# A change to a kernel

A Trainium2 kernel in Tile. Each change is traced through the code before it is run; then its result is given, and at the end why.

## The inputs

From the reference program:

~~~python
D_MODEL = 1024
BATCH = 1
SEQ = 1024
DEPTH = 1
GRID_W = 64
CTX_LEN = 256
HEAD_DIM = 64
N_Q_HEADS = 8
N_KV_HEADS = 2
GROUP = N_Q_HEADS // N_KV_HEADS
WINDOW = 128
BLOCK = 128
ROPE_THETA = 10000.0
N_FOURIER_GROUPS = 4
FOURIER_GROUP_CH = 128
FOURIER_W = N_FOURIER_GROUPS * FOURIER_GROUP_CH
Q_W = N_Q_HEADS * HEAD_DIM
KV_W = N_KV_HEADS * HEAD_DIM
IN_W = Q_W + 2 * KV_W + FOURIER_W + 2 * D_MODEL
D_FF = 2816
CONV_WIDTH = 3
EPS = 1e-6
NEG = -1e30
kernel_name = "hybrid_swa_fnet_convffn_dit_block"
_drawn_inputs = setup_inputs
def setup_inputs(seed: int = 0) -> dict:
    key = jax.random.key(seed)
    ks = jax.random.split(key, 19)
    f32 = jnp.float32
    D = D_MODEL
    def nrm(k, shape, s):
        return jax.random.normal(k, shape, f32) * s
    return {
        'x': nrm(ks[0], (BATCH, SEQ, D), 1.0),
        'c': nrm(ks[1], (BATCH, D), 1.0),
        'ctx': nrm(ks[2], (BATCH, CTX_LEN, D), 1.0),
        'c_ctx': nrm(ks[3], (D,), 1.0),
        'w_mod': nrm(ks[4], (DEPTH, D, 6 * D), 0.5 * D ** -0.5),
        'b_mod': nrm(ks[5], (DEPTH, 6 * D), 0.01),
        'g_pre1': 1.0 + nrm(ks[6], (DEPTH, D), 0.05),
        'g_post1': 1.0 + nrm(ks[7], (DEPTH, D), 0.05),
        'g_pre2': 1.0 + nrm(ks[8], (DEPTH, D), 0.05),
        'g_post2': 1.0 + nrm(ks[9], (DEPTH, D), 0.05),
        'w_in': nrm(ks[10], (DEPTH, D, IN_W), D ** -0.5),
        'sink': nrm(ks[11], (DEPTH, N_Q_HEADS), 0.5),
        'w_pa': nrm(ks[12], (DEPTH, Q_W, D), Q_W ** -0.5),
        'w_pf': nrm(ks[13], (DEPTH, FOURIER_W, D), FOURIER_W ** -0.5),
        'w_out': nrm(ks[14], (DEPTH, D, D), D ** -0.5),
        'w_up': nrm(ks[15], (DEPTH, D, 2 * D_FF), D ** -0.5),
        'conv_w': nrm(ks[16], (DEPTH, CONV_WIDTH, D_FF), CONV_WIDTH ** -0.5),
        'conv_b': nrm(ks[17], (DEPTH, D_FF), 0.01),
        'w_down': nrm(ks[18], (DEPTH, D_FF, D), D_FF ** -0.5),
    }
def setup_inputs(seed=0):
    import zlib
    import numpy as np
    out = dict(_drawn_inputs(seed))
    spreads = {}
    factors = {'b_mod': 3.678,
     'g_pre1': 3.364,
     'g_post1': 3.702,
     'g_pre2': 2.998,
     'g_post2': 3.798,
     'sink': 64.0,
     'conv_b': 28.297}
    for name, (base, spread) in spreads.items():
        noise = np.random.default_rng([zlib.crc32(name.encode()), seed]).standard_normal(out[name].shape)
        drawn = base * np.exp(spread * noise) if base else spread * noise
        out[name] = __import__('jax').numpy.asarray(drawn.astype(out[name].dtype))
    for name, factor in factors.items():
        out[name] = (out[name] * factor).astype(out[name].dtype)
    return out
~~~

## The kernel

This version passes the check below. Parts that the changes do not touch are left out, as marked.

~~~python
import math
from contextlib import ExitStack
import numpy as np
import concourse.bass as bass
import concourse.tile as tile
from concourse import mybir
from concourse._compat import with_exitstack
F = mybir.dt.float32
R = mybir.dt.float32r
AF = mybir.ActivationFunctionType
ALU = mybir.AluOpType
AX = mybir.AxisListType
P = 128
D = 1024
S = 1024
L = 256
NT = S // P
KT = D // P
NH, NKV, HD, GRP = 8, 2, 64, 4
FF = 2816
NF = FF // P
EPS = 1e-6
SCALE = HD ** -0.5
Q0, K0, V0, F0, GA0, GF0 = 0, 512, 640, 768, 1280, 2304
NEG = -1e30
VC, VCC, VG1, VG2, VSH1, VSC1, VSH2, VSC2, VCB, VCW = 0, 8, 16, 24, 32, 40, 48, 56, 64, 86
VROWS = VCW + 3 * NF
def fbits(ap):
    return ap.bitcast(F)
@with_exitstack
def block_kernel(ctx: ExitStack, tc: tile.TileContext, t: dict, out: bass.AP, dbg: dict):
    nc = tc.nc
    PSUM = bass.MemoryType.PSUM
    def pool(name, bufs=1, side=None, space=None):
        kw = {}
        if side:
            kw["side"] = side
        if space:
            kw["space"] = space
        return tc.alloc_tile_pool(name=name, bufs=bufs, reuse_waits="tile", **kw) if space != bass.MemoryType.DRAM else tc.alloc_tile_pool(name=name, bufs=bufs, space=space)
# ... lines 41 to 43 left out
    def dscr(name, shape, dtype=F):
        return dram.tile(shape, dtype, tag=name, name=name)
    def s(name, dtype=F):
        return spool.tile([P, 512], dtype, tag="s", name=name, bufs=40)
    load = nc.sync.dma_start
    store = nc.sync.dma_start
    copy = nc.scalar.copy
    def tt(out, a, b, op, eng=None):
        return (eng or nc.vector).tensor_tensor(out=out, in0=a, in1=b, op=op)
    def add(out, a, b, eng=None):
        return tt(out, a, b, ALU.add, eng)
    def sub(out, a, b, eng=None):
        return tt(out, a, b, ALU.subtract, eng)
    def mul(out, a, b, eng=None):
        return tt(out, a, b, ALU.mult, eng)
    def split(hi, lo, src, hi_eng="act"):
        if hi_eng == "act":
            copy(hi, src)
        else:
            nc.vector.tensor_copy(hi, src)
        sub(lo, src, fbits(hi))
    def mm3(ps, a, b, start, stop):
        (ah, al), (bh, bl) = a, b
        nc.tensor.matmul(ps, ah, bh, start=start, stop=False, skip_group_check=True)
        nc.tensor.matmul(ps, ah, bl, start=False, stop=False, skip_group_check=True)
        nc.tensor.matmul(ps, al, bh, start=False, stop=stop, skip_group_check=True)
    ident = const.tile([P, P], F, name="ident")
    load(out=ident, in_=t["ident"])
    ones = const.tile([P, P], F, name="ones")
    nc.vector.memset(ones, 1.0)
    vec = const.tile([P, VROWS], F, name="vec")
    sv = const.tile([P, 16], F, name="sv")
    ax = const.tile([P, 2, KT], F, name="ax")
    sx = const.tile([P, 2, KT], F, name="sx")
    a2 = const.tile([P, KT], F, name="a2")
    s2 = const.tile([P, KT], F, name="s2")
# ... lines 80 to 87 left out
    def tiny(name, n, bufs=4, dtype=F):
        return small.tile([P, n], dtype, tag=f"ty{n}", name=name, bufs=bufs)
    def rstd_of(parts, name):
# ... lines 91 to 97 left out
        n1 = tiny(f"n1{name}", 1, 16)
        nc.vector.scalar_tensor_tensor(out=n1, in0=r, scalar=v, in1=r, op0=ALU.mult, op1=ALU.mult)
        nc.vector.tensor_scalar(out=n1, in0=n1, scalar1=-0.5, scalar2=1.5, op0=ALU.mult, op1=ALU.add)
        r2 = tiny(f"r2{name}", 1, 16)
        mul(r2, r, n1)
        return r2
    def transpose8(xn, psf, name):
        res = []
        for kh in range(2):
            pt = psf(f"pt{name}{kh}")
            for k in range(4):
                nc.tensor.transpose(pt[:, k * P:(k + 1) * P], xn[kh][:, k * P:(k + 1) * P], ident)
            res.append(pt)
        return res
    MOV = {"P1": "B11", "P2": "B21", "P3": "B22", "P4": "T4n", "P5": "T1", "P6": "T2", "P7": "T3"}
    OPS = ("B11", "B21", "T2", "T1", "T3", "T4n", "B22")
    def hb_tiles(hp, ops, n, ta="ha", tb="hb"):
        res = {}
        for o in ops:
            a = [hp.tile([P, 3, 512], R, tag=ta, name=f"{o}a{i}", bufs=n) for i in range(2)]
            b = [hp.tile([P, 1, 512], R, tag=tb, name=f"{o}b{i}", bufs=n) for i in range(2)]
            res[o] = list(zip(a, b))
        return res
    def hb_put(hb, o, c, src):
        src = src.rearrange("p (k n) -> p k n", k=4)
        for i, ks in ((0, slice(0, 3)), (1, slice(3, 4))):
            split(*(x[i][:, :, c * P:(c + 1) * P] for x in hb[o]), src[:, ks, :])
    def moving(hb):
        return {o: [[a[:, 0, :], a[:, 1, :], a[:, 2, :], b[:, 0, :]] for a, b in hb[o]] for o in hb}
    def hb_rest(hb, h, t2):
        for c in range(4):
            sub(t2[c], h[c, 1], t2[c], nc.gpsimd)
            hb_put(hb, "T4n", c, t2[c])
        for c in range(4):
            hb_put(hb, "B22", c, h[c + 4, 1])
    START = [(0, "P1"), (1, "P1"), (0, "P5"), (1, "P5"), (0, "P2"), (1, "P2"), (0, "P6"), (1, "P6"), (0, "P7"), (1, "P7"), (0, "P4"), (0, "P3")]
    STA = {"P1": "A11", "P2": "A12", "P3": "S4", "P4": "A22", "P5": "S1", "P6": "S2", "P7": "S3"}
    BANK = {"P1": "X", "P6": "X", "P7": "X", "P4": "X", "P5": "Y", "P3": "Y", "P2": "Z"}
    FIRST = {"P1", "P5", "P2"}
    def wino_items(n, start=()):
        items = list(start)
        for i in range(n + 1):
            for p in ("P1", "P2", "P4", "P3", "P6", "P5", "P7"):
                j = i - 1 if p in ("P4", "P3") else i
                if 0 <= j < n and (j, p) not in items:
                    items.append((j, p))
        return items
    def wino(pairs, items, psf, hooks):
        st = [dict() for _ in pairs]
        def do_load(j, keys=("A11", "A21", "A12", "A22")):
            ld, _, nm, _, nk = pairs[j]
            for k in keys:
                if k not in st[j]:
                    st[j][k] = s(f"{k}_{nm}")[:, :nk * P]
                    ld(k, st[j][k])
        def do_add(j, o):
# ... lines 154 to 156 left out
            if o == "S1":
                d[o] = s(f"{o}_{nm}")[:, :w]
                add(d[o], d["A21"], d["A22"], nc.gpsimd)
            elif o == "S3":
                d[o] = d["A21"]
                sub(d[o], d["A11"], d["A21"], nc.gpsimd)
            elif o == "S2":
                d[o] = d["A11"]
                sub(d[o], d["S1"], d["A11"], nc.gpsimd)
# ... lines 166 to 168 left out
        def do_conv(j, p):
            if p in st[j]:
                return
            nm, w = pairs[j][2], pairs[j][4] * P
            st[j][p] = (s(f"h{p}_{nm}", R)[:, :w], s(f"l{p}_{nm}", R)[:, :w])
            split(*st[j][p], st[j][STA[p]])
            rest(j)
        def rest(j):
            if "P1" in st[j] and "S3" in st[j]:
                do_add(j, "S2")
                if "P2" in st[j]:
                    do_add(j, "S4")
        def do_mm(j, p):
            d, (_, _, nm, hb, nk) = st[j], pairs[j]
            b = BANK[p]
            if p in FIRST:
                d[b] = psf(f"{b}_{nm}")
            hi, lo = d[p]
            bh, bl = hb[MOV[p]]
            for k in range(nk):
                mm3(d[b], (hi[:, k * P:(k + 1) * P], lo[:, k * P:(k + 1) * P]), (bh[k], bl[k]),
                    p in FIRST and k == 0, k == nk - 1)
        def do_evac(j, p):
            d, ev, nm = st[j], pairs[j][1], pairs[j][2]
            if p in ("P1", "P6", "P7"):
                d["s" + p] = s(f"sn{p}_{nm}")
                copy(d["s" + p], d["X"])
            q = {"P2": (11, "Z", "sP1"), "P3": (12, "Y", "sP6"), "P4": (21, "X", None), "P7": (22, "Y", "sP7")}.get(p)
            return ev(q[0], d[q[1]], d.get(q[2])) if q else None
# ... lines 198 to 200 left out
        def lead(k):
            for ahead, what in ((11, "l"), (5, "a"), (3, "c")):
                if 0 <= k + ahead < m:
                    j, p = items[k + ahead]
                    if what == "c":
                        do_conv(j, p)
                    elif j not in seen[what]:
                        seen[what].add(j)
                        if what == "l":
# ... lines 210 to 214 left out
        def main(k):
            do_mm(*items[k])
            with tc.high_priority(offset=300):
                post[k + 1] = do_evac(*items[k])
            if post.get(k):
                post[k]()
        def run(k0, k1):
            for k in range(k0, k1):
                for h in hooks.get(k, ()):
                    h()
                lead(k)
                if k >= 0:
                    main(k)
            if k1 == m and post.get(m):
                post[m]()
        def mm(k):
            do_mm(*items[k])
        def evac(k):
            post[k + 1] = do_evac(*items[k])
            if post.get(k):
                post[k]()
        return run, lead, main, do_load, do_conv, do_add, mm, evac
    psA = pool("psA", 1, space=PSUM)
    def ps(name):
        return psA.tile([P, 512], F, tag="ps", name=name, bufs=8)
    for r0 in range(0, VROWS, P):
        nr = min(P, VROWS - r0)
        vt = s(f"vt{r0}")
        load(out=vt[:nr, :P], in_=t["vecs"][r0:r0 + nr, :])
        pv = ps(f"pv{r0}")
        nc.tensor.transpose(pv[:, :nr], vt[:nr, :P], ident[:nr, :nr])
        copy(vec[:, r0:r0 + nr], pv[:, :nr])
    nc.scalar.activation(out=sv, in_=vec[:, VC:VC + 16], func=AF.Sigmoid)
    mul(sv, sv, vec[:, VC:VC + 16])
    hbp = pool("hb1", 1, side="right")
    hb = hb_tiles(hbp, ("B11", "T1"), 4, "ga", "gb")
    misc = pool("miscW", 1, side="left")
    x_in = t["x"]
    w_mod = t["w_mod"]
    hraw = {}
    def wm_load(k, c0):
        wm = misc.tile([P, 512], F, tag="wm", name=f"wm{c0}_{k}", bufs=6)
        load(out=wm, in_=w_mod[k * P:(k + 1) * P, c0:c0 + 512])
        return wm
    xs, wms = {}, {}
    junk = misc.tile([P, 512], F, tag="junk", name="junk")
    def x_load(tk):
        xs[tk] = [s(f"x{tk}{i}") for i in range(2)]
        for i in range(2):
            load(out=xs[tk][i], in_=x_in[tk * P:(tk + 1) * P, i * 512:(i + 1) * 512])
    def wm_stage(q):
        for w in range(2):
            for k2 in range(KT // 2):
                i = w * 4 + k2
                if i == 7 and q % 2:
                    a = misc.tile([P, 512], F, tag="wm", name=f"wm{q}", bufs=6)
                elif (q % 2 * 8 + i) % 3 == 0:
                    st_.append(hbp.tile([P, 3, 512], F, tag="ha", name=f"ws{q}{i}", bufs=10))
                    a = st_[-1][:, 0, :]
                else:
                    a = st_[-1][:, (q % 2 * 8 + i) % 3, :]
                wms[q, w, k2] = a.rearrange("p (k c) -> p k c", k=2)
                c0 = w * D + q * 256
                load(out=wms[q, w, k2], in_=w_mod[k2 * 256:(k2 + 1) * 256, c0:c0 + 256].rearrange("(k p) c -> p k c", p=P))
    st_ = []
    def x_square(tk):
        if tk % 2 == 0:
            xss[tk] = tiny(f"ss{tk}", 4, 16)
        ss = xss[tk - tk % 2]
        for i in range(2):
            nc.scalar.activation(out=junk, in_=xs[tk][i], func=AF.Square, accum_out=ss[:, tk % 2 * 2 + i:tk % 2 * 2 + i + 1])
    xss = {}
    def x_scale(tk):
        ss, nm = xss[tk], f"x{tk}"
        v = tiny(f"v{nm}", 2, 8)
        add(v, ss[:, 0:4:2], ss[:, 1:4:2])
        nc.vector.tensor_scalar(out=v, in0=v, scalar1=1.0 / D, scalar2=EPS, op0=ALU.mult, op1=ALU.add)
        sq = tiny(f"sq{nm}", 2, 8)
        nc.scalar.activation(out=sq, in_=v, func=AF.Sqrt)
        r = tiny(f"r{nm}", 2, 8)
        nc.vector.reciprocal(out=r, in_=sq)
        n1 = tiny(f"n1{nm}", 2, 8)
        mul(n1, r, r)
        mul(n1, n1, v)
        nc.vector.tensor_scalar(out=n1, in0=n1, scalar1=-0.5, scalar2=1.5, op0=ALU.mult, op1=ALU.add)
        r2 = tiny(f"r2{nm}", 2, 8)
        mul(r2, r, n1)
        for t_ in range(2):
            xt = xs[tk + t_]
            nc.vector.tensor_scalar_mul(xt[0], xt[0], r2[:, t_:t_ + 1])
            nc.gpsimd.tensor_scalar(out=xt[1], in0=xt[1], scalar1=r2[:, t_:t_ + 1], scalar2=1.0, op0=ALU.mult, op1=ALU.mult)
    def affine(out, src, kh, eng, ks):
        for k in ks:
            a, b = ax[:, 0, kh * 4 + k:kh * 4 + k + 1], sx[:, 0, kh * 4 + k:kh * 4 + k + 1]
            o, i = out[:, k * P:(k + 1) * P], src[:, k * P:(k + 1) * P]
            if eng is None:
                nc.scalar.activation(out=o, in_=i, func=AF.Identity, scale=a, bias=b)
            else:
                eng.tensor_scalar(out=o, in0=i, scalar1=a, scalar2=b, op0=ALU.mult, op1=ALU.add)
    def x_turn(tk):
        pt = transpose8(xs[tk], ps, f"x{tk}")
        hraw[tk, 1] = s(f"hr{tk}1")
        (nc.vector.tensor_copy if tk % 2 else copy)(hraw[tk, 1], pt[1])
        xs[tk] = pt[0]
    def x_first(tk, ks=range(4)):
        if ks[0] == 0:
            hraw[tk, 0] = s(f"hr{tk}0")
        affine(hraw[tk, 0], xs[tk], 0, nc.vector if tk % 2 else None, ks)
    def x_second(tk, ks, eng):
        affine(hraw[tk, 1], hraw[tk, 1], 1, eng, ks)
    modp = {}
    def mod_mm(q):
        acc = ps(f"ad{q}")
        for w in range(2):
            for k in range(KT):
                nc.tensor.matmul(acc[:2, w * 256:(w + 1) * 256], sv[:, k:16:8], wms[q, w, k // 2][:, k % 2, :],
                                 start=k == 0, stop=k == KT - 1)
        modp[q] = acc
    def mod_end(q):
        row = small.tile([2, 512], F, tag="row", name=f"row{q}", bufs=2)
        nc.vector.tensor_copy(row, modp[q][:2, :])
        pm = ps(f"pm{q}")
        for i in range(4):
            nc.tensor.transpose(pm[:, 2 * i:2 * i + 2], row[:, i * P:(i + 1) * P], ident[:2, :2])
        modp[q] = pm
        mod_vec(q, 0)
    def mod_vec(q, c):
        pm = modp[q]
        k0, ks = 2 * q, slice(2 * q, 2 * q + 2)
        add(sx[:, c, ks], pm[:, c:4:2], vec[:, VSH1 + k0:VSH1 + k0 + 2])
        add(ax[:, c, ks], pm[:, 4 + c:8:2], vec[:, VSC1 + k0:VSC1 + k0 + 2])
        nc.vector.scalar_tensor_tensor(out=ax[:, c, ks], in0=ax[:, c, ks], scalar=1.0, in1=vec[:, VG1 + k0:VG1 + k0 + 2],
                                       op0=ALU.add, op1=ALU.mult)
    w_in = t["w_in"]
    ropet = [[misc.tile([P, 512], F, tag=f"rope{i}{h}", name=f"rope{i}{h}") for h in range(2)] for i in range(2)]
    def rope_load():
        for i in range(2):
            for h in range(2):
                load(out=ropet[i][h], in_=t["rope"][i, :, h * 512:(h + 1) * 512])
    SWAP = [(i + 16) % 32 for i in range(32)]
    def w_quads(w, c1, c2):
        def ld(key, q):
            c, kh = (c1, c2)[int(key[1]) - 1], int(key[2]) - 1
            load(out=q.rearrange("p (k c) -> p k c", k=4),
                 in_=w[kh * 512:(kh + 1) * 512, c:c + P].rearrange("(k p) c -> p k c", p=P))
        return ld
    def raw_evac(post, name):
        def ev(q, pst, sn):
            d = s(f"c{q}_{name}")
            if sn is None:
                copy(d, pst)
            else:
                add(d, pst, sn)
            return lambda: post(q // 10 - 1, q % 10 - 1, d)
        return ev
    def rope_split(src, h, name):
        sh = s(f"sh{name}")
        nc.vector.stream_shuffle(sh, src, SWAP)
        mul(sh, sh, ropet[1][h], nc.gpsimd)
        mul(src, src, ropet[0][h])
        add(src, src, sh, nc.gpsimd)
        hi, lo = s(f"rh{name}", R), s(f"rl{name}", R)
        split(hi, lo, src)
        return hi, lo
    def post_kv(m, h, d):
        if m == 0:
            hi, lo = rope_split(d, h, f"k{h}")
            store(out=kh_d[:, h * 512:(h + 1) * 512], in_=fbits(hi))
            store(out=kl_d[:, h * 512:(h + 1) * 512], in_=fbits(lo))
        else:
            store(out=v_d[:, h * 512:(h + 1) * 512], in_=d)
    def post_q(j):
        def post(m, h, d):
            r = (j + m) * P
            hi, lo = rope_split(d, h, f"q{j + m}{h}")
            store(out=qh_d[r:r + P, h * 512:(h + 1) * 512], in_=fbits(hi))
            store(out=ql_d[r:r + P, h * 512:(h + 1) * 512], in_=fbits(lo))
        return post
    def post_g(j):
        def post(m, h, d):
            nc.scalar.activation(out=d, in_=d, func=AF.Sigmoid)
            store(out=(sga_d, sgf_d)[m][j * P:(j + 1) * P, h * 512:(h + 1) * 512], in_=d)
        return post
    ft = {}
    def post_f(j):
        def post(m, h, d):
            ft[j + m, h] = d
        return post
    mov = moving(hb)
    def w_in_pair(c1, c2, post, nm):
        return (w_quads(w_in, c1, c2), raw_evac(post, nm), nm, mov, 4)
    def g_pair(j):
        return w_in_pair(GA0 + j * P, GF0 + j * P, post_g(j), f"g{j}")
    pairs = []
    for j in range(6):
        pairs.append(g_pair(j))
        if j == 1:
            pairs.append(w_in_pair(K0, V0, post_kv, "kv"))
        if j in (2, 4):
            pairs.append(w_in_pair(Q0 + (j - 2) * P, Q0 + (j - 1) * P, post_q(j - 2), f"q{j - 2}"))
    pairs += [w_in_pair(F0 + j * P, F0 + (j + 1) * P, post_f(j), f"f{j}") for j in (0, 2)]
    pairs += [g_pair(j) for j in (6, 7)]
    items = wino_items(len(pairs), START)
    hooks = {}
    def at(k, *fns):
        hooks.setdefault(k, []).extend(fns)
    def gate_rows(i, h):
        def done(acc):
            pg = ps(f"pg{i}{h}")
            nc.tensor.matmul(pg, ones, acc, start=True, stop=True)
            bt, gp = s(f"bt{i}{h}"), s(f"gp{i}{h}")
            load(out=bt, in_=t["rows"][2 * i:2 * i + 1, h * 512:(h + 1) * 512].to_broadcast([P, 512]))
            load(out=gp, in_=t["rows"][2 * i + 1:2 * i + 2, h * 512:(h + 1) * 512].to_broadcast([P, 512]))
            add(bt, pg, bt)
            mul(bt, bt, gp, nc.gpsimd)
            store(out=gt_d[i, :, h * 512:(h + 1) * 512], in_=bt)
        return done
    def col_vec(w, h):
        def done(acc):
            pc = ps(f"pc{w}{h}")
            for k in range(4):
                nc.tensor.matmul(pc[:, k:k + 1], acc[:, k * P:(k + 1) * P], ones[:, 0:1], start=True, stop=True)
            ks = slice(h * 4, h * 4 + 4)
            if w == 0:
                add(s2[:, ks], pc[:, :4], vec[:, VSH2 + h * 4:VSH2 + h * 4 + 4])
            else:
                add(a2[:, ks], pc[:, :4], vec[:, VSC2 + h * 4:VSC2 + h * 4 + 4])
                nc.vector.scalar_tensor_tensor(out=a2[:, ks], in0=a2[:, ks], scalar=1.0, in1=vec[:, VG2 + h * 4:VG2 + h * 4 + 4],
                                               op0=ALU.add, op1=ALU.mult)
        return done
    groups = []
    for h in range(2):
        for c0, done in ((2 * D, gate_rows(0, h)), (3 * D, col_vec(0, h)), (4 * D, col_vec(1, h)), (5 * D, gate_rows(1, h))):
            groups.append((c0 + h * 512, done))
    wmt, accs = {}, {}
    def adaln_load(i):
        wmt[i] = wm_load(i % KT, groups[i // KT][0])
    def adaln_step(i):
        g, k = divmod(i, KT)
        if k == 0:
            accs[g] = s(f"acc{g}")
            nc.vector.tensor_scalar_mul(accs[g], wmt[i], sv[:, 0:1])
        else:
            nc.vector.scalar_tensor_tensor(out=accs[g], in0=wmt[i], scalar=sv[:, k:k + 1], in1=accs[g], op0=ALU.mult, op1=ALU.add)
    A0 = 18
    for i in range(64):
        at(A0 + i, lambda i=i: adaln_load(i))
        at(A0 + i + 4, lambda i=i: adaln_step(i))
        if i % KT == KT - 1:
            at(A0 + i + 7, lambda g=i // KT: groups[g][1](accs[g]))
    hcr, hc, cxt, wkv = {}, {}, {}, {}
    def ctx_norm(i):
        xt = [s(f"cx{i}{h}") for h in range(2)]
        ss = tiny(f"css{i}", 2, 8)
        for h in range(2):
            load(out=xt[h], in_=t["ctx"][i * P:(i + 1) * P, h * 512:(h + 1) * 512])
            junk = s(f"jc{i}{h}")
            nc.scalar.activation(out=junk, in_=xt[h], func=AF.Square, accum_out=ss[:, h:h + 1])
        r = rstd_of(ss, f"c{i}")
        for h in range(2):
            nc.vector.tensor_scalar_mul(xt[h], xt[h], r)
        cxt[i] = xt
    def ctx_turn(i):
        for kh, pt in enumerate(transpose8(cxt[i], ps, f"c{i}")):
            for k in range(4):
                kk = kh * 4 + k
                if i == 0 and k % 2 == 0:
                    hcr[kk // 2] = s(f"hcr{kk // 2}")
                o = (kk % 2) * L + i * P
                nc.vector.tensor_scalar(out=hcr[kk // 2][:, o:o + P], in0=pt[:, k * P:(k + 1) * P], scalar1=ax[:, 1, kk:kk + 1],
                                        scalar2=sx[:, 1, kk:kk + 1], op0=ALU.mult, op1=ALU.add)
    def ctx_split():
        for j in range(4):
            hc[j] = (s(f"hch{j}", R), s(f"hcl{j}", R))
            split(*hc[j], hcr[j])
    fold = {}
    tu = small.tile([P, 8], F, tag="tu", name="tu")
    tu2 = small.tile([P, 8], F, tag="tu2", name="tu2")
    pt_ = small.tile([P, 16], F, tag="pt_", name="pt_")
# ... lines 494 to 510 left out
    NI = len(items)
    at(NI - 13, lambda: ctx_norm(0), lambda: ctx_norm(1))
    for g in range(4):
        at(NI - 10 + 2 * g, lambda g=g: fold_group(g))
    at(NI - 8, lambda: ctx_turn(0))
    at(NI - 6, lambda: ctx_turn(1))
    at(NI - 4, ctx_split)
    run, lead, main, pre, conv, sums, mm, evac = wino(pairs, items, ps, hooks)
    with tc.manual_schedule():
        for tk in range(4):
# ... lines 521 to 529 left out
        wm_stage(2)
        wm_stage(3)
        for j in range(2):
            pre(j, ("A12",))
        rope_load()
        hb.update(hb_tiles(hbp, [o for o in OPS if o not in hb], 10))
        mov.update(moving(hb))
        x_square(0)
        x_square(1)
        x_scale(0)
        x_square(2)
        x_square(3)
        x_scale(2)
        for tk in range(4):
            x_turn(tk)
        mod_mm(0)
        mod_end(0)
        mod_mm(1)
        for tk in range(4):
            x_first(tk, (0, 1))
        mod_end(1)
        for tk in range(4):
            x_first(tk, (2, 3))
        for tk in range(4):
            hb_put(hb, "B11", tk, hraw[tk, 0])
            if tk % 2:
                conv(tk // 2, "P1")
        mm(0)
        mod_vec(0, 1)
        mod_vec(1, 1)
        for j in range(2):
            sums(j, "S1")
            sums(j, "S3")
        for tk in range(4, NT):
            x_square(tk)
            if tk % 2:
                x_scale(tk - 1)
        x_turn(4)
        x_turn(5)
        mm(1)
        x_turn(6)
        x_turn(7)
        evac(0)
        mod_mm(2)
        for tk in range(4, NT):
            x_first(tk)
        evac(1)
        for tk in range(4, NT):
            sub(hraw[tk - 4, 0], hraw[tk, 0], hraw[tk - 4, 0], nc.gpsimd)
            hb_put(hb, "T1", tk - 4, hraw[tk - 4, 0])
        conv(0, "P5")
        conv(1, "P5")
        mod_end(2)
        engs = (nc.vector, None, nc.gpsimd, nc.vector)
        for c in range(NT):
            x_second(c, (0, 1), engs[c % 4])
        mod_vec(2, 1)
        mm(2)
        mod_mm(3)
        mod_end(3)
        mm(3)
        for c in range(4):
            x_second(c, (2, 3), engs[c % 4])
            hb_put(hb, "B21", c, hraw[c, 1])
        mod_vec(3, 1)
        conv(0, "P2")
        conv(1, "P2")
        evac(2)
        evac(3)
        mm(4)
        t2s = {}
        for c in range(4):
            x_second(c + 4, (2, 3), engs[c % 4])
            t2s[c] = s(f"t2a{c}")
            sub(t2s[c], hraw[c + 4, 1], hraw[c, 0], nc.gpsimd if c % 2 else None)
            hb_put(hb, "T2", c, t2s[c])
        for k in range(-12, 6):
# ... lines 607 to 614 left out
    run(6, len(items))
    misc.release()
    hbp.release()
    mid = pool("mid", 1, side="right")
    def m2(name, dtype=F):
        return mid.tile([P, 512], dtype, tag="m", name=name, bufs=28)
    def mp(name, w, dtype=F):
        return mid.tile([P, 640], dtype, tag="p", name=name, bufs=12)[:, :w]
    def m4(name, dtype=F):
        return mid.tile([P, 1024], dtype, tag="l", name=name, bufs=6)
# ... lines 625 to 636 left out
    load(out=c128[:, :2 * P], in_=t["dftc"])
    alt = s("alt")
    load(out=alt, in_=t["alt"].to_broadcast([P, 512]))
    pkv = [ps(f"pkv{m}") for m in range(2)]
    for j in range(4):
        wr = s(f"wkv{j}")
        load(out=wr.rearrange("p (k c) -> p k c", k=2), in_=w_in[j * 256:(j + 1) * 256, K0:K0 + 256].rearrange("(k p) c -> p k c", p=P))
        wh, wl = s(f"wkvh{j}", R), s(f"wkvl{j}", R)
        split(wh, wl, wr)
        for k in range(2):
            for m in range(2):
                o = k * 256 + m * P
                mm3(pkv[m][:, :L], (wh[:, o:o + P], wl[:, o:o + P]), tuple(x[:, k * L:(k + 1) * L] for x in hc[j]),
                    j == 0 and k == 0, j == 3 and k == 1)
    kc = m2("kc", R)
    kcs = s("kcs", R)
    split(kcs[:, :L], kcs[:, L:], pkv[0][:, :L])
    for kv in range(NKV):
        load(out=fbits(kc[0:64, kv * L:(kv + 1) * L]), in_=fbits(kcs[kv * 64:(kv + 1) * 64, :L]))
        load(out=fbits(kc[64:128, kv * L:(kv + 1) * L]), in_=fbits(kcs[kv * 64:(kv + 1) * 64, L:]))
# ... lines 657 to 659 left out
    def v_stack(i, src):
        pv = ps(f"pvs{i}")
        for k in range(2):
            nc.tensor.transpose(pv[:, k * P:(k + 1) * P], src[:, k * P:(k + 1) * P], ident)
        vt = m2(f"vst{i}", R)
        hi = vt.rearrange("p (b x d) -> p b x d", b=4, x=2)
        pvv = pv[:, :256].rearrange("p (b d) -> p b d", b=4)
        copy(hi[:, :, 0, :], pvv)
        sub(hi[:, :, 1, :], pvv, fbits(hi[:, :, 0, :]))
        vst[2 * i] = (vt, 0)
        vst[2 * i + 1] = (vt, 2 * P)
    vT = [s(f"vT{h}") for h in range(2)]
    for h in range(2):
        load(out=vT[h], in_=v_d[:, h * 512:(h + 1) * 512])
# ... lines 674 to 677 left out
    for kv in range(NKV):
        kt_ = m4(f"kst{kv}", R)
        load(out=fbits(kt_[0:64, :]), in_=kh_d[kv * 64:(kv + 1) * 64, :])
        load(out=fbits(kt_[64:128, :]), in_=kl_d[kv * 64:(kv + 1) * 64, :])
        kst.append(kt_)
    ptu = ps("ptu")
    nc.tensor.matmul(ptu[:, :8], c128[:, :P], tu, start=True, stop=True)
    tuo = small.tile([P, 8], F, tag="tuo", name="tuo")
    nc.vector.tensor_copy(tuo, ptu[:, :8])
# ... lines 687 to 689 left out
    def ps1(name, tag="ps", bufs=2):
        return psB.tile([P, 512], F, tag=tag, name=name, bufs=bufs)
    four, chan = {}, {}
    def dft_chan(g):
        chan[g] = []
        for w in range(2):
            pa_ = ps1(f"pab{g}{w}", "pt")
            for j in range(4):
                nc.tensor.matmul(pa_[:, j * P:(j + 1) * P], fold[g][w][:, j * P:(j + 1) * P], c128[:, w * P:(w + 1) * P], start=True, stop=True)
            hi, lo = s(f"abh{g}{w}", R), s(f"abl{g}{w}", R)
            split(hi, lo, pa_)
            chan[g].append((hi, lo))
    def dft_pos(g):
        pq = [ps1(f"ppq{g}{w}") for w in range(2)]
# ... lines 704 to 706 left out
        tmp = s(f"ftm{g}")
        nc.vector.scalar_tensor_tensor(out=tmp, in0=alt, scalar=tuo[:, 4 + g:5 + g], in1=pq[0], op0=ALU.mult, op1=ALU.add)
        o0, o1 = s(f"fr0{g}"), s(f"fr1{g}")
        sub(o0, tmp, pq[1])
# ... lines 711 to 715 left out
    mask = miscA.tile([P, 1152], F, tag="mask", name="mask")
    load(out=mask, in_=t["mask"])
    snk = miscA.tile([P, NH], F, tag="snk", name="snk")
    load(out=snk, in_=t["sink"].to_broadcast([P, NH]))
    nsnk = miscA.tile([P, NH], F, tag="nsnk", name="nsnk")
    nc.vector.tensor_scalar_mul(nsnk, snk, -1.0)
    aT = {(kv, h): m4(f"aT{kv}{h}") for kv in range(NKV) for h in range(2)}
    def att_load(b, kv):
        nm = f"{b}{kv}"
        qs = []
        for i, src in enumerate((qh_d, ql_d)):
            q_ = miscA.tile([P, 512], R, tag="q", name=f"qs{nm}{i}", bufs=6)
            for half in range(2):
                load(out=fbits(q_[half * 64:half * 64 + 64, :]).rearrange("p (g q) -> p g q", g=GRP),
                     in_=src[kv * 256:(kv + 1) * 256, b * P:(b + 1) * P].rearrange("(g d) q -> d g q", d=HD))
            qs.append(q_)
        return qs
    class Unit:
        def __init__(self, b, kv):
            self.b, self.kv, self.nm = b, kv, f"{b}{kv}"
            self.k0, self.k1 = max(0, b - 1), min(NT, b + 2)
            self.nl = (self.k1 - self.k0) * P
            self.w = self.nl + L
            mo = P if b == 0 else 0
            self.mk = mask[:, 640:640 + self.w] if b == NT - 1 else mask[:, mo:mo + self.w]
            self.tiles = list(range(self.k0, self.k1)) + [8, 9]
            self.qs = att_load(b, kv)
            self.pt, self.parts = [], {}
        def score(self, g):
# ... lines 745 to 747 left out
            ssc = psB.tile([P, 1024], F, tag="ss", name=f"ss{self.nm}{g}", bufs=2)
            for i in range(2):
                nc.tensor.matmul(ssc[:, lo:512], self.qs[i][:, g * P:(g + 1) * P], kst[self.kv][:, self.k0 * P:self.k1 * P], start=i == 0, stop=i == 1)
            for i in range(2):
                nc.tensor.matmul(ssc[:, 512:768], self.qs[i][:, g * P:(g + 1) * P], kc[:, self.kv * L:(self.kv + 1) * L], start=i == 0, stop=i == 1)
            p_ = mp(f"p{self.nm}{g}", self.w)
            nc.vector.tensor_tensor_reduce(out=p_, in0=ssc[:, lo:768], in1=self.mk, op0=ALU.add, op1=ALU.max, scale=1.0,
                                           scalar=-3.0e38, accum_out=self.mx[:, g:g + 1])
            self.pt.append(p_)
        def guard(self):
            hs = slice(self.kv * GRP, self.kv * GRP + GRP)
            self.m = tiny(f"nm{self.nm}", 4, 16)
            nc.vector.scalar_tensor_tensor(out=self.m, in0=self.mx, scalar=-SCALE, in1=nsnk[:, hs], op0=ALU.mult, op1=ALU.min)
            self.es, self.sm = tiny(f"es{self.nm}", 4, 16), tiny(f"sm{self.nm}", 4, 16)
            add(self.es, snk[:, hs], self.m)
            nc.scalar.activation(out=self.es, in_=self.es, func=AF.Exp)
        def exp(self, g):
            nc.scalar.activation(out=self.pt[g], in_=self.pt[g], func=AF.Exp, scale=SCALE, bias=self.m[:, g:g + 1], accum_out=self.sm[:, g:g + 1])
        def norm(self):
            add(self.sm, self.sm, self.es)
            nc.vector.reciprocal(out=self.sm, in_=self.sm)
            for g in range(GRP):
                nc.gpsimd.tensor_scalar(out=self.pt[g], in0=self.pt[g], scalar1=self.sm[:, g:g + 1], scalar2=1.0, op0=ALU.mult, op1=ALU.mult)
        def turn(self, j):
            pp = ps1(f"pp{self.nm}{j}", "pt")
            for g in range(GRP):
                nc.tensor.transpose(pp[:, g * P:(g + 1) * P], self.pt[g][:, j * P:(j + 1) * P], ident)
            self.parts[j] = (m2(f"ph{self.nm}{j}", R), m2(f"pl{self.nm}{j}", R))
            split(*self.parts[j], pp)
        def prod(self, j):
            if j == 0:
                self.po = ps1(f"po{self.nm}")
            n = len(self.tiles)
            vt, off = vst[self.tiles[j]]
            v_ = vt[:, off + self.kv * P:off + (self.kv + 1) * P]
            for i in range(2):
                nc.tensor.matmul(self.po, v_, self.parts[j][i], start=j == 0 and i == 0, stop=j == n - 1 and i == 1, skip_group_check=True)
        def fold(self):
            tp = m2(f"tp{self.nm}")
            copy(tp[64:128, :], self.po[0:64, :])
            a4 = aT[self.kv, self.b // 4].rearrange("p (k n) -> p k n", k=2)
            c0 = (self.b % 4) * P
            for e in range(2):
                add(a4[e * 64:(e + 1) * 64, :, c0:c0 + P],
                    self.po[64:128, :].rearrange("p (k e n) -> p k e n", k=2, e=2)[:, :, e, :],
                    tp[64:128, :].rearrange("p (k e n) -> p k e n", k=2, e=2)[:, :, e, :])
    def merge_w(w, j, nm):
        raw = s(f"w{nm}{j}")
        load(out=raw.rearrange("p (k c) -> p k c", k=4), in_=w[:, j * P:(j + 1) * P].rearrange("(k p) c -> p k c", p=P))
        hi, lo = s(f"wh{nm}{j}", R), s(f"wl{nm}{j}", R)
        split(hi, lo, raw)
        return hi, lo
    pfw, pfs = {}, {}
    def pf_weights(j):
        if j < KT:
            pfw[j] = merge_w(t["w_pf"], j, "pf")
# ... lines 804 to 817 left out
    def att_split(h):
        for kv in range(NKV):
            for k in range(2):
                j = kv * 2 + k
                ah[j, h] = (s(f"ah{j}{h}", R), s(f"al{j}{h}", R))
                split(*ah[j, h], aT[kv, h][:, k * 512:(k + 1) * 512])
# ... lines 824 to 846 left out
    def pf_half(i):
        return lambda part: pf_tile(i // 2, i % 2, part)
    U = [(b, kv) for b in range(NT) for kv in range(NKV)]
    NU = len(U)
    def unit(i):
        if 0 <= i < NU and isinstance(U[i], tuple):
            U[i] = Unit(*U[i])
        return U[i] if 0 <= i < NU else None
# ... lines 855 to 875 left out
    def ps(name):
        return psC.tile([P, 512], F, tag="ps", name=name, bufs=8)
    hbl = pool("hbl", 1, side="left")
    miscO = pool("miscO", 1, side="left")
    G1 = [miscO.tile([P, 512], F, tag=f"G1{h}", name=f"G1{h}") for h in range(2)]
    for h in range(2):
        load(out=G1[h], in_=gt_d[0, :, h * 512:(h + 1) * 512])
    def so(name):
        return miscO.tile([P, 512], F, tag="so", name=name, bufs=9)
    ow = pool("ow", 1, side="right")
    def o2(name, tag, n):
        return ow.tile([P, 512], R, tag=tag, name=name, bufs=n)
    msp, wo, w0s = {}, {}, []
    def wo_load(k, h):
        raw = s(f"wor{k}{h}")
        load(out=raw, in_=t["w_out"][k * P:(k + 1) * P, h * 512:(h + 1) * 512])
        if h == 0:
            if k == 0:
                w0 = [hbl.tile([P, 3, 512], R, tag="ha", name=f"w0a{i}", bufs=4)[:, j, :] for i in range(4) for j in range(3)]
                w0s.extend(w0 + [hbl.tile([P, 1, 512], R, tag="hb", name=f"w0b{i}", bufs=4)[:, 0, :] for i in range(4)])
            wo[k, h] = (w0s[2 * k], w0s[2 * k + 1])
        else:
            wo[k, h] = (o2(f"woh{k}{h}", "w1", 16), o2(f"wol{k}{h}", "w1", 16))
        split(*wo[k, h], raw)
# ... lines 900 to 902 left out
        load(out=sg, in_=sga_d[j * P:(j + 1) * P, h * 512:(h + 1) * 512])
        load(out=mf, in_=mf_d[j * P:(j + 1) * P, h * 512:(h + 1) * 512])
# ... lines 905 to 918 left out
    ssy = small.tile([P, NT, 2], F, tag="ssy", name="ssy")
    def y_mm(tk, h):
        y = ps(f"y{tk}{h}")
        ts_ = slice((tk % 4) * P, (tk % 4) * P + P)
        for k in range(KT):
            mm3(y, tuple(x[:, ts_] for x in msp[k, tk // 4]), wo[k, h], k == 0, k == KT - 1)
        if h == 1:
            xr[tk] = [so(f"xr{tk}{i}") for i in range(2)]
            for i in range(2):
                load(out=xr[tk][i], in_=x_in[tk * P:(tk + 1) * P, i * 512:(i + 1) * 512])
        nc.scalar.activation(out=so(f"jy{tk}{h}"), in_=y, func=AF.Square, accum_out=ssy[:, tk, h:h + 1])
        return y
# ... lines 931 to 945 left out
    def y_turn(tk):
        for kh, pt in enumerate(transpose8(zn[tk], ps, f"z{tk}")):
            h2[tk, kh] = s(f"h2{tk}{kh}")
            for k in range(4):
                kk = kh * 4 + k
                if kh == 0:
                    nc.scalar.activation(out=h2[tk, kh][:, k * P:(k + 1) * P], in_=pt[:, k * P:(k + 1) * P], func=AF.Identity,
                                         scale=a2[:, kk:kk + 1], bias=s2[:, kk:kk + 1])
                else:
                    nc.vector.tensor_scalar(out=h2[tk, kh][:, k * P:(k + 1) * P], in0=pt[:, k * P:(k + 1) * P], scalar1=a2[:, kk:kk + 1],
                                            scalar2=s2[:, kk:kk + 1], op0=ALU.mult, op1=ALU.add)
# ... lines 957 to 977 left out
    HF = NF // 2
    CH = [(c, min(3, HF - c)) for c in range(0, HF, 3)]
    g_d = {(c, kh): dscr(f"g_d{c}{kh}", [nk * P, S]) for c, (_, nk) in enumerate(CH) for kh in range(2)}
    def up_pair(f):
        gt = {}
        def finish():
            u = ubuf[f % 2]
            cw = [vec[:, VCW + w * NF + f:VCW + w * NF + f + 1] for w in range(3)]
            tb = miscF[0].tile([P, S], F, tag="tb", name=f"tb{f}", bufs=2)
# ... lines 987 to 1012 left out
    def d_load(c, kh, n):
        k0, nk = CH[c]
        res = []
        for k in range(nk):
            raw = s(f"wd{c}{kh}{n}{k}")
            r = (kh * HF + k0 + k) * P
            load(out=raw, in_=w_down[r:r + P, n * 512:(n + 1) * 512])
            res.append(raw)
        return res
    def d_put(c, o, src):
        slot = (c * 7 + OPS.index(o)) % 9
        parts = []
        for i in range(2):
            if slot < 7:
                hp, n = (hbl, 4) if slot < 2 else (hbp, 10)
                a = hp.tile([P, 3, 512], R, tag="ha", name=f"d{o}{c}{i}", bufs=n)
                parts.append([a[:, k, :] for k in range(3)])
            else:
                hp, n = (hbl, 4) if slot == 7 and i == 0 else (hbp, 10)
                parts.append([hp.tile([P, 1, 512], R, tag="hb", name=f"d{o}{c}{i}{k}", bufs=n)[:, 0, :] for k in range(3)])
# ... lines 1033 to 1035 left out
    def d_prep(c):
        R_ = {}
        nk = CH[c][1]
        def b11():
            R_[11] = d_load(c, 0, 0)
            d_put(c, "B11", R_[11])
        def b21():
            d_put(c, "B21", d_load(c, 1, 0))
        def tees():
            R_[12] = d_load(c, 0, 1)
            R_[22] = d_load(c, 1, 1)
            for k in range(nk):
                sub(R_[11][k], R_[12][k], R_[11][k], nc.gpsimd)
            R_["T2"] = [s(f"dT2{c}{k}") for k in range(nk)]
            for k in range(nk):
                sub(R_["T2"][k], R_[22][k], R_[11][k])
            for k in range(nk):
                sub(R_[12][k], R_[22][k], R_[12][k], nc.gpsimd)
        def t4():
            r = d_load(c, 1, 0)
            for k in range(nk):
                sub(R_["T2"][k], r[k], R_["T2"][k], nc.gpsimd)
# ... lines 1058 to 1061 left out
    ssd = small.tile([P, NT, 2], F, tag="ssd", name="ssd")
    x1t = {}
    def y_tile(i, n):
        if (i * 2 + n) < 5:
            return s(f"yd{i}{n}")
        return miscD[0].tile([P, 512], F, tag="yd", name=f"yd{i}{n}", bufs=11)
    def down_pair(c, m):
        k0, nk = CH[c]
        last = c == len(CH) - 1
        def ld(key, q):
            i, kh = int(key[1]) - 1, int(key[2]) - 1
            load(out=q.rearrange("p (k c) -> p k c", k=nk),
                 in_=g_d[c, kh][:, (2 * m + i) * P:(2 * m + i + 1) * P].rearrange("(k p) c -> p k c", p=P))
# ... lines 1075 to 1102 left out
            def post():
                add(y, y, sn, None if last and m == NT // 2 - 1 else nc.gpsimd)
                if last:
                    finish(i, n)
            return post
        return ev, ld
    START = [(0, "P1"), (1, "P1"), (0, "P2"), (1, "P2"), (0, "P6"), (1, "P6"), (0, "P5"), (1, "P5"), (0, "P7"), (1, "P7"), (0, "P4"), (0, "P3")]
# ... lines 1110 to 1127 left out
    def swap_misc():
        miscF[0].release()
        miscD.append(pool("miscD", 1, side="left"))
    def load_g2():
        for h in range(2):
            G2.append(s(f"G2{h}"))
            load(out=G2[h], in_=gt_d[1, :, h * 512:(h + 1) * 512])
# ... lines 1135 to 1148 left out
    for i in range(2):
        u = miscF[0].tile([P, S + 2], F, tag=f"u{i}", name=f"u{i}")
# ... lines 1151 to 1160 left out
    def t_one(c):
        sub(h2[c, 0], h2[c + 4, 0], h2[c, 0])
        t2[c] = s(f"t2f{c}")
        sub(t2[c], h2[c + 4, 1], h2[c, 0])
        sub(h2[c + 4, 0], h2[c + 4, 1], h2[c + 4, 0], nc.gpsimd)
        hb_put(hb, "T2", c, t2[c])
# ... lines 1167 to 1236 left out
def kernel(**inputs):
    import concourse.bacc as _bacc
    from concourse.bass_utils import run_bass_kernel_spmd as _run
    a = _arrays({k: np.asarray(v) for k, v in inputs.items()})
    nc = _bacc.Bacc("TRN2", target_bir_lowering=False, num_devices=1, dynamic_dma_scratch_size=2048)
    t = {k: nc.dram_tensor(f"in_{k}", v.shape, mybir.dt.from_np(v.dtype), kind="ExternalInput").ap() for k, v in a.items()}
    o = nc.dram_tensor("out_0", (S, D), F, kind="ExternalOutput").ap()
    with tile.TileContext(nc, schedule_with_timeline_sim=True) as tc:
        block_kernel(tc, t, o, {})
    r = _run(nc, [{f"in_{k}": v for k, v in a.items()}], core_ids=[0])
    return r.results[0]["out_0"].reshape(1, S, D)
~~~

## The check

Each version is built for the chip and then run in the instruction-level simulator with its race detector on. The run must end, and the outputs must be finite and agree with the reference within bounds. A version can fail by a data race, a semaphore race, a deadlock, NaN or inf, wrong values, a read of memory that it has not written, or a refusal by the build. The simulator fills memory that was never written with NaN and refuses most reads of bytes that still belong to an earlier tile. Tile gives a tile its slot at its first write; tiles of one tag take their slots in the order in which the code first writes them, while other ready work may be reordered; a deadlock over slots is found when the kernel is built.

## Change 1, to the kernel above

~~~diff
--- before.py
+++ after.py
@@ -262,20 +262,20 @@
         xs[tk] = [s(f"x{tk}{i}") for i in range(2)]
         for i in range(2):
             load(out=xs[tk][i], in_=x_in[tk * P:(tk + 1) * P, i * 512:(i + 1) * 512])
+    def wm_quarter(a, q, k):
+        load(out=a.rearrange("p (w c) -> p w c", w=2),
+             in_=w_mod[k * P:(k + 1) * P, :2 * D].rearrange("p (w c) -> p w c", w=2)[:, :, q * 256:(q + 1) * 256])
     def wm_stage(q):
-        for w in range(2):
-            for k2 in range(KT // 2):
-                i = w * 4 + k2
-                if i == 7 and q % 2:
-                    a = misc.tile([P, 512], F, tag="wm", name=f"wm{q}", bufs=6)
-                elif (q % 2 * 8 + i) % 3 == 0:
+        for k in range(KT):
+            i = q % 2 * 8 + k
+            if i == 15:
+                a = misc.tile([P, 512], F, tag="wm", name=f"wm{q}", bufs=6)
+            else:
+                if i % 3 == 0:
                     st_.append(hbp.tile([P, 3, 512], F, tag="ha", name=f"ws{q}{i}", bufs=10))
-                    a = st_[-1][:, 0, :]
-                else:
-                    a = st_[-1][:, (q % 2 * 8 + i) % 3, :]
-                wms[q, w, k2] = a.rearrange("p (k c) -> p k c", k=2)
-                c0 = w * D + q * 256
-                load(out=wms[q, w, k2], in_=w_mod[k2 * 256:(k2 + 1) * 256, c0:c0 + 256].rearrange("(k p) c -> p k c", p=P))
+                a = st_[-1][:, i % 3, :]
+            wms[q, k] = a
+            wm_quarter(a, q, k)
     st_ = []
     def x_square(tk):
         if tk % 2 == 0:
@@ -323,12 +323,23 @@
     def x_second(tk, ks, eng):
         affine(hraw[tk, 1], hraw[tk, 1], 1, eng, ks)
     modp = {}
+    def mod_acc(q, ks):
+        if ks[0] == 0:
+            modp[q] = s(f"ma{q}")
+        for k in ks:
+            if k == 0:
+                nc.vector.tensor_scalar_mul(modp[q], wms[q, k], sv[:, 0:1])
+            else:
+                nc.vector.scalar_tensor_tensor(out=modp[q], in0=wms[q, k], scalar=sv[:, k:k + 1], in1=modp[q], op0=ALU.mult, op1=ALU.add)
+    def mod_sum(q, c, acc):
+        pm = ps(f"pm{q}{c}")
+        for i in range(4):
+            nc.tensor.matmul(pm[:, i:i + 1], acc[:, i * P:(i + 1) * P], ones[:, 0:1], start=True, stop=True)
+        mod_vec(q, c, pm[:, :4])
     def mod_mm(q):
         acc = ps(f"ad{q}")
-        for w in range(2):
-            for k in range(KT):
-                nc.tensor.matmul(acc[:2, w * 256:(w + 1) * 256], sv[:, k:16:8], wms[q, w, k // 2][:, k % 2, :],
-                                 start=k == 0, stop=k == KT - 1)
+        for k in range(KT):
+            nc.tensor.matmul(acc[:2, :], sv[:, k:16:8], wms[q, k], start=k == 0, stop=k == KT - 1)
         modp[q] = acc
     def mod_end(q):
         row = small.tile([2, 512], F, tag="row", name=f"row{q}", bufs=2)
@@ -336,13 +347,12 @@
         pm = ps(f"pm{q}")
         for i in range(4):
             nc.tensor.transpose(pm[:, 2 * i:2 * i + 2], row[:, i * P:(i + 1) * P], ident[:2, :2])
-        modp[q] = pm
-        mod_vec(q, 0)
-    def mod_vec(q, c):
-        pm = modp[q]
+        for c in range(2):
+            mod_vec(q, c, pm[:, c:8:2])
+    def mod_vec(q, c, pm):
         k0, ks = 2 * q, slice(2 * q, 2 * q + 2)
-        add(sx[:, c, ks], pm[:, c:4:2], vec[:, VSH1 + k0:VSH1 + k0 + 2])
-        add(ax[:, c, ks], pm[:, 4 + c:8:2], vec[:, VSC1 + k0:VSC1 + k0 + 2])
+        add(sx[:, c, ks], pm[:, 0:2], vec[:, VSH1 + k0:VSH1 + k0 + 2])
+        add(ax[:, c, ks], pm[:, 2:4], vec[:, VSC1 + k0:VSC1 + k0 + 2])
         nc.vector.scalar_tensor_tensor(out=ax[:, c, ks], in0=ax[:, c, ks], scalar=1.0, in1=vec[:, VG1 + k0:VG1 + k0 + 2],
                                        op0=ALU.add, op1=ALU.mult)
     w_in = t["w_in"]
@@ -442,26 +452,33 @@
                 nc.vector.scalar_tensor_tensor(out=a2[:, ks], in0=a2[:, ks], scalar=1.0, in1=vec[:, VG2 + h * 4:VG2 + h * 4 + 4],
                                                op0=ALU.add, op1=ALU.mult)
         return done
-    groups = []
+    groups = [(q, 8, lambda acc, q=q: mod_sum(q, 1, acc)) for q in range(2)]
     for h in range(2):
         for c0, done in ((2 * D, gate_rows(0, h)), (3 * D, col_vec(0, h)), (4 * D, col_vec(1, h)), (5 * D, gate_rows(1, h))):
-            groups.append((c0 + h * 512, done))
+            groups.append((c0 + h * 512, 0, done))
     wmt, accs = {}, {}
     def adaln_load(i):
-        wmt[i] = wm_load(i % KT, groups[i // KT][0])
+        g, k = divmod(i, KT)
+        if g < 2:
+            wmt[i] = misc.tile([P, 512], F, tag="wm", name=f"wmc{i}", bufs=6)
+            wm_quarter(wmt[i], g, k)
+        else:
+            wmt[i] = wm_load(k, groups[g][0])
     def adaln_step(i):
         g, k = divmod(i, KT)
+        o = groups[g][1] + k
         if k == 0:
             accs[g] = s(f"acc{g}")
-            nc.vector.tensor_scalar_mul(accs[g], wmt[i], sv[:, 0:1])
+            nc.vector.tensor_scalar_mul(accs[g], wmt[i], sv[:, o:o + 1])
         else:
-            nc.vector.scalar_tensor_tensor(out=accs[g], in0=wmt[i], scalar=sv[:, k:k + 1], in1=accs[g], op0=ALU.mult, op1=ALU.add)
-    A0 = 18
-    for i in range(64):
-        at(A0 + i, lambda i=i: adaln_load(i))
-        at(A0 + i + 4, lambda i=i: adaln_step(i))
+            nc.vector.scalar_tensor_tensor(out=accs[g], in0=wmt[i], scalar=sv[:, o:o + 1], in1=accs[g], op0=ALU.mult, op1=ALU.add)
+    def a0(i):
+        return 7 + i * 7 // 8
+    for i in range(80):
+        at(a0(i), lambda i=i: adaln_load(i))
+        at(a0(i) + 4, lambda i=i: adaln_step(i))
         if i % KT == KT - 1:
-            at(A0 + i + 7, lambda g=i // KT: groups[g][1](accs[g]))
+            at(a0(i) + 7, lambda g=i // KT: groups[g][2](accs[g]))
     hcr, hc, cxt, wkv = {}, {}, {}, {}
     def ctx_norm(i):
         xt = [s(f"cx{i}{h}") for h in range(2)]
@@ -539,15 +556,16 @@
         x_scale(0)
         x_square(2)
         x_square(3)
+        mod_acc(0, (0, 1))
         x_scale(2)
         for tk in range(4):
             x_turn(tk)
-        mod_mm(0)
-        mod_end(0)
-        mod_mm(1)
+        mod_acc(0, range(2, 8))
+        mod_sum(0, 0, modp[0])
+        mod_acc(1, range(8))
         for tk in range(4):
             x_first(tk, (0, 1))
-        mod_end(1)
+        mod_sum(1, 0, modp[1])
         for tk in range(4):
             x_first(tk, (2, 3))
         for tk in range(4):
@@ -555,8 +573,6 @@
             if tk % 2:
                 conv(tk // 2, "P1")
         mm(0)
-        mod_vec(0, 1)
-        mod_vec(1, 1)
         for j in range(2):
             sums(j, "S1")
             sums(j, "S3")
@@ -583,7 +599,6 @@
         engs = (nc.vector, None, nc.gpsimd, nc.vector)
         for c in range(NT):
             x_second(c, (0, 1), engs[c % 4])
-        mod_vec(2, 1)
         mm(2)
         mod_mm(3)
         mod_end(3)
@@ -591,7 +606,6 @@
         for c in range(4):
             x_second(c, (2, 3), engs[c % 4])
             hb_put(hb, "B21", c, hraw[c, 1])
-        mod_vec(3, 1)
         conv(0, "P2")
         conv(1, "P2")
         evac(2)
~~~

### Trace

1. Hunks in order.
 - `wm_quarter` and `wm_stage`: staged `w_mod` blocks become [128, 2, 256] per k, in tags "ha" (10) and "wm" (6).
 - `mod_acc` and `mod_sum` are new: a Vector accumulation in an "s" tile, then four one-column matmuls into a "ps" bank.
 - `mod_mm` uses one 512-column matmul per k. `mod_end` calls `mod_vec` for both c, and `mod_vec` takes a [P, 4] view.
 - `groups` gains two entries and a middle field for the `sv` offset. The hooks run from `a0(i)` for 80 steps instead of 64.
 - Prologue: q = 0, 1 go through `mod_acc`/`mod_sum`, and the four separate `mod_vec(q, 1)` calls are gone.

2. Staging slots. For even q, i = 0..7; for odd q, i = 8..15. New "ha" tiles open at i = 0, 3, 6, 9, 12, and i = 15 goes to `misc`. That makes five "ha" tiles per two q, hence 10 for q 0..3, plus two "wm" tiles. At i = 8, `st_[-1]` is the tile opened at i = 6, column 2. At i = 14 it is the tile opened at 12, column 2. No two keys share a column. Are the ten slots needed before the last read? `hb_tiles(hbp, ..., 10)` creates 5 × 2 "ha" tiles, the first written by `hb_put(hb, "B21", ...)`. That is emitted after `mod_acc(0)`, `mod_acc(1)`, `mod_mm(2)` and `mod_mm(3)`, so every reader of a staged tile precedes it.

3. Contents of a block. `w_mod[k*P:(k+1)*P, :2*D]` split with w=2 gives c = 1024; columns q·256..q·256+255 of each half fit `a` viewed as [P, 2, 256]. Column j < 256 of `a` is a shift column and j ≥ 256 a scale column, with the contraction row on the partitions. The DMA has 128 partitions and 1 KiB runs.

4. `mod_mm`. `acc[:2, :]` is 512 fp32, one whole bank, with stationary `sv[:, k:16:8]` of two columns. One start at k = 0 and one stop at k = 7 form a single group. The Trainium skill's PSUM page limits an output to one bank of 512 fp32; this is exactly that. Formerly there were two sequential groups in the bank; that case disappears.

5. `mod_end` indexing. The transposes put chunk i, row c at column 2i + c. `pm[:, c:8:2]` picks c, c+2, c+4, c+6. Within `mod_vec`, `pm[:, 0:2]` is c, c+2, the old `c:4:2`; `pm[:, 2:4]` is c+4, c+6, the old `4 + c:8:2`. The values match.

6. `mod_sum`. Matmul i has stationary `acc[:, i*P:(i+1)*P]` and moving `ones[:, 0:1]`, so output partition m holds the sum over rows of column i·128+m. i = 0, 1 are shift chunks 2q and 2q+1; i = 2, 3 scale chunks. `mod_vec` reads 0:2 as shift and 2:4 as scale, with k0 = 2q. Do four `start=True` matmuls in one bank damage one another? A start clears has_written bits of the bank, not data, and nothing here accumulates across instructions afterwards, so the earlier columns keep their results.

7. Which conditioning vector? `sv` columns 0..7 come from VC, 8..15 from VCC. `mod_acc` uses `sv[:, k:k + 1]`, k 0..7, and the prologue then calls `mod_sum(q, 0, ...)`. The hook groups 0, 1 have offset 8, so o = 8..15, and finish with `mod_sum(q, 1, acc)`. The other groups have offset 0, as before. The two c values are not swapped.

8. Is each `ax`/`sx` column written before its first read? `x_first(tk, (0, 1))` reads columns 0, 1, written by `mod_sum(0, 0, ...)` just before. `x_first(tk, (2, 3))` follows `mod_sum(1, 0, ...)`. `x_second` (0, 1) reads columns 4, 5 after `mod_end(2)`; (2, 3) reads 6, 7 after `mod_end(3)`. For c = 1, the first printed reader is `ctx_turn(0)`. There are 13 pairs and 7 items each, so NI = 91 and the read is at hook 83. Group 0 finishes at a0(7)+7 = 13+7 = 20, group 1 at a0(15)+7 = 20+7 = 27. q 2, 3 are written by `mod_end`. All eight columns are ready.

9. Do all hooks fire? `run(6, len(items))` visits 6..90. The first is a0(0) = 7. The last is a0(79) = 7 + 69 = 76, its step at 80 and its finish at 83. None is lost.

10. "wm" slots. a0 gives 7, 7, 8, 9, 10, 11, 12, 13, 14, 14: two loads where i is 0 or 1 mod 8. For one key, the steps are appended by smaller i and so run before the loads. After the loads at hook k, the unread blocks are those with a0 in k−3..k. Four adjacent keys hold at most 5, and 6 slots exist. `wm1` and `wm3` were read by `mod_acc(1, range(8))` and `mod_mm(3)` before hook 7. No load waits for a step emitted later.

11. "s" slots, 40. At `mod_acc(0, (0, 1))` the printed tiles are at most 16 x, 8 quads and 2 vt, so `ma0` is about the 27th. x_turn adds four hr tiles while freeing eight x. `ma1` comes next, and both are dead before `x_first(tk, (2, 3))`, ahead of the later peak of 16 hr tiles. In the loop, `acc{g}` lives from 11+7g to 20+7g, so two overlap for a few hooks; with period 8 and span 10 the old hooks also overlapped by two. The new early window starts at hook 11. The last START item before it, (0, "P4"), needs T4n, and (0, "P3") needs B22, so the raw halves have been emitted away by then. An estimate for four pairs there is below 30. `lead` and lines 607 to 614 are left out, so this total cannot be closed exactly.

12. PSUM banks, 8. After the x_turns of 0..3, four pt tiles are held, and pm00 and pm10 come one at a time; formerly ad and pm tiles stood there, and pm was kept until `mod_vec(q, 1)`. At mod_mm(2), two X banks, four pt and ad2 make 7. Pressure falls. In the loop each finish takes one bank briefly, as `col_vec` does.

13. Engine legality and ordering. `mod_acc` runs on Vector with SBUF inputs all starting at partition 0. The two adds in `mod_vec` each read one PSUM input and one SBUF input. The chain in `modp[q]` is a same-engine read after write, which the skill's Vector page says needs a semaphore; these are tracked tile accesses, for which Tile generates the waits. `modp[q]` is rebound per q and consumed before any reuse.

14. Weighing. No located place yields a fault. The riskiest new access is the c = 1 columns of `ax`/`sx`, now written from hooks and read by `ctx_turn`; it is closed by `at(a0(i) + 7, ...)`, giving 20 and 27 against 83. The residual doubt is slot pressure through the unseen `lead` lines. The forecast is that this version passes.

Verdict before the run: it passes the check (chance of passing: 88 in 100).

### Result

The version passed the check.

## Why change 1 passed

A near version produced NaN or inf:

~~~text
NonfiniteError: gt_d_82 has 65536 nan elements, 100%
~~~

From that version to this one:

~~~diff
--- before.py
+++ after.py
@@ -473,10 +473,11 @@
         else:
             nc.vector.scalar_tensor_tensor(out=accs[g], in0=wmt[i], scalar=sv[:, o:o + 1], in1=accs[g], op0=ALU.mult, op1=ALU.add)
-    A0 = 8
+    def a0(i):
+        return 7 + i * 7 // 8
     for i in range(80):
-        at(A0 + i, lambda i=i: adaln_load(i))
-        at(A0 + i + 4, lambda i=i: adaln_step(i))
+        at(a0(i), lambda i=i: adaln_load(i))
+        at(a0(i) + 4, lambda i=i: adaln_step(i))
         if i % KT == KT - 1:
-            at(A0 + i + 7, lambda g=i // KT: groups[g][2](accs[g]))
+            at(a0(i) + 7, lambda g=i // KT: groups[g][2](accs[g]))
     hcr, hc, cxt, wkv = {}, {}, {}, {}
     def ctx_norm(i):
~~~

The place most easily broken is the end of the hook schedule. The 13 pairs give 91 items, and `run(6, len(items))` calls hooks 6 to 90 only; a later key is silently dropped. This change raises the streamed steps from 64 to 80. With `return 7 + i * 7 // 8` the last load is at 76, its step at 80 and its finish at 83, so all ten groups complete.

The near version used `A0 = 8`. Its last step (i = 79) falls at 8 + 79 + 4 = 91 and the last finish at 8 + 79 + 7 = 94, both past 90. Group 9 is `gate_rows(1, h)` for h = 1, so its `store(out=gt_d[i, :, h * 512:(h + 1) * 512], in_=bt)` is never emitted. The other half of `gt_d[1]` comes from group 5, `gate_rows(1, h)` for h = 0, which finishes at 8 + 47 + 7 = 62 and is stored; group 8 is `col_vec(1, h)` and finishes at 86. The missing half is 128 × 512 = 65536 elements, the count in `gt_d_82 has 65536 nan elements, 100%`. The message does not name the slice; the count and the arithmetic make it very likely the one that `load_g2` reads. The rule comes from the code (the range of `run`) and the stated check (unwritten memory is NaN).

The kernel before the change ended at 18 + 63 + 7 = 88. The c = 1 columns are also in time: hooks 20 and 27 against `ctx_turn(0)` at 83.

On a chip. No chip run of this version is shown, and a pass in the simulator leaves that open.

The trace in hindsight. The forecast was right. Step 9 decided it: hooks 6 to 90, last finish 83, which is exactly the bound that the near version misses at 94. Recounted and correct: a0(7) + 7 = 20, a0(15) + 7 = 27, at most 5 live "wm" blocks of 6, `acc{g}` from 11+7g to 20+7g, 7 banks at `mod_mm(2)`. Step 14 named the `ctx_turn` read as the riskiest access, although its margin is 56 hooks; the end of the hook range had only 7. Step 11 rested on left-out lines and estimates ("about the 27th", "below 30"). The pass settles that the 40 "s" slots build without deadlock, not what their peak is.

To carry over. When a change adds steps to work hung on numbered hooks, compute the last key, finish included, and compare it with the last index that the runner visits, since a dropped hook can leave its output unwritten without an error when the kernel is built.
